# A change to a kernel

A Trainium2 kernel in Tile for eight cores. Each change is traced through the code before it is run; then its result is given, and at the end why.

## The inputs

From the reference program:

~~~python
D_MODEL = 1024
BATCH = 1
SEQ = 512
DEPTH = 2
GRID_W = 64
CTX_LEN = 256
ROPE_THETA = 10000.0
NORM_EPS = 1e-6
NEG_INF = -1e30
BLOCK = 128
WINDOW = 128
A_HEADS = 8
A_KV_HEADS = 2
A_HEAD_DIM = 64
B_HEADS = 4
B_QK_DIM = 64
B_V_DIM = 2 * B_QK_DIM
A_Q_W = A_HEADS * A_HEAD_DIM
A_KV_W = A_KV_HEADS * A_HEAD_DIM
B_QK_W = B_HEADS * 2 * B_QK_DIM
B_V_W = B_HEADS * B_V_DIM
AB_Q_W = A_Q_W + B_QK_W
AB_IN_W = AB_Q_W + 2 * A_KV_W + B_QK_W + B_V_W
AB_OUT_W = A_Q_W + B_V_W
C_HEADS = 16
C_Q_LORA = 384
C_KV_LORA = 256
C_NOPE = 64
C_ROPE = 32
C_V = 64
C_IN_W = C_Q_LORA + C_KV_LORA + C_ROPE
C_OUT_W = C_HEADS * C_V
FFN_HIDDEN = ((8 * D_MODEL + 3 * 256 - 1) // (3 * 256)) * 256
N_EVEN = (DEPTH + 1) // 2
N_ODD = DEPTH // 2
F32 = jnp.float32
kernel_name = 'hybrid_dit_swa_diff_mla_prefix'
_drawn_inputs = setup_float32
def setup_float32(seed: int = 0) -> dict:
    key = jax.random.key(0)
    ks = jax.random.split(key, 20)
    def nrm(k, shape, scale):
        return jax.random.normal(k, shape, F32) * scale
    d = D_MODEL
    return {
        'x': nrm(ks[0], (BATCH, SEQ, d), 1.0),
        'c': nrm(ks[1], (BATCH, d), 1.0),
        'ctx': nrm(ks[2], (BATCH, CTX_LEN, d), 1.0),
        'c_ctx': nrm(ks[3], (d,), 1.0),
        'ada_w': nrm(ks[4], (DEPTH, d, 6 * d), 0.5 * d ** -0.5),
        'ada_b': nrm(ks[5], (DEPTH, 6 * d), 0.01),
        'norm_g': 1.0 + nrm(ks[6], (DEPTH, 4, d), 0.05),
        'ffn_w13': nrm(ks[7], (DEPTH, d, 2 * FFN_HIDDEN), d ** -0.5),
        'ffn_w2': nrm(ks[8], (DEPTH, FFN_HIDDEN, d), FFN_HIDDEN ** -0.5),
        'ab_w_in': nrm(ks[9], (N_EVEN, d, AB_IN_W), d ** -0.5),
        'ab_w_out': nrm(ks[10], (N_EVEN, AB_OUT_W, d), AB_OUT_W ** -0.5),
        'ab_sink': nrm(ks[11], (N_EVEN, A_HEADS), 0.5),
        'diff_lambda': nrm(ks[12], (N_EVEN, 4, B_QK_DIM), 0.1),
        'diff_subln_g': 1.0 + nrm(ks[13], (N_EVEN, B_V_DIM), 0.05),
        'mla_w_in': nrm(ks[14], (N_ODD, d, C_IN_W), d ** -0.5),
        'mla_q_norm_g': 1.0 + nrm(ks[15], (N_ODD, C_Q_LORA), 0.05),
        'mla_kv_norm_g': 1.0 + nrm(ks[16], (N_ODD, C_KV_LORA), 0.05),
        'mla_wq_b': nrm(ks[17], (N_ODD, C_Q_LORA, C_HEADS * (C_NOPE + C_ROPE)), C_Q_LORA ** -0.5),
        'mla_wkv_b': nrm(ks[18], (N_ODD, C_KV_LORA, C_HEADS * (C_NOPE + C_V)), C_KV_LORA ** -0.5),
        'mla_w_out': nrm(ks[19], (N_ODD, C_OUT_W, d), C_OUT_W ** -0.5),
    }
def setup_float32(seed=0):
    import zlib
    import numpy as np
    out = dict(_drawn_inputs(seed))
    spreads = {}
    factors = {'ab_sink': 55.296,
     'diff_lambda': 3.827,
     'diff_subln_g': 3.257,
     'mla_q_norm_g': 8.0,
     'mla_kv_norm_g': 3.924}
    for name, (base, spread) in spreads.items():
        noise = np.random.default_rng([zlib.crc32(name.encode()), seed]).standard_normal(out[name].shape)
        drawn = base * np.exp(spread * noise) if base else spread * noise
        out[name] = jnp.asarray(drawn.astype(out[name].dtype))
    for name, factor in factors.items():
        out[name] = (out[name] * factor).astype(out[name].dtype)
    return out
def setup_inputs():
    return {k: jnp.asarray(v).astype(jnp.bfloat16) for k, v in setup_float32(0).items()}
~~~

## The kernel

This version passes the check below. Parts that the changes do not touch are left out, as marked.

~~~python
import math
import numpy as np
import ml_dtypes
import concourse.bass as bass
import concourse.tile as tile
from concourse import mybir
ALL = ("core_a", "core_b", "hbm")
BF = mybir.dt.bfloat16
F32 = mybir.dt.float32
ACTF = mybir.ActivationFunctionType
OP = mybir.AluOpType
AX = mybir.AxisListType
G8 = [list(range(8))]
EPS = 1e-6
LAM_INIT0 = 0.8 - 0.6 * math.exp(-0.3 * 0)
def input_shard_spec():
    return {
        "c": (None, ALL),
        "c_ctx": (ALL,),
        "ada_w": (None, ALL, None),
        "ffn_w2": (None, ALL, None),
        "ab_sink": (None, ALL),
        "mla_wq_b": (None, None, ALL),
        "mla_wkv_b": (None, None, ALL),
    }
def _rot(dim):
    half, quarter = dim // 2, dim // 4
    r = np.zeros((dim, dim), np.float32)
    for b in (0, half):
        for i in range(quarter):
            r[b + i, b + quarter + i] = -1.0
            r[b + quarter + i, b + i] = 1.0
    return r
def _tables(dim):
    half, quarter = dim // 2, dim // 4
    inv = (10000.0 ** (-np.arange(0, half, 2, dtype=np.float32) / half)).astype(np.float32)
    n = np.arange(512)
    row, col = (n // 64).astype(np.float32), (n % 64).astype(np.float32)
    ang = np.zeros((dim, 512), np.float32)
    for b, pos in ((0, row), (half, col)):
        a = pos[None, :] * inv[:, None]
        ang[b:b + quarter] = a
        ang[b + quarter:b + half] = a
    return np.cos(ang), np.sin(ang)
# ... lines 45 to 48 left out
    def put(name, arr, row0=0):
        nonlocal off
        full = np.zeros((128, arr.shape[1]), np.float32)
        full[row0:row0 + arr.shape[0]] = arr
        cols[name] = (off, off + arr.shape[1])
        parts.append(full)
        off += arr.shape[1]
# ... lines 56 to 75 left out
def kernel(tc, ins, outs):
# ... lines 77 to 80 left out
    V, S, P, T = nc.vector, nc.scalar, nc.gpsimd, nc.tensor
    from contextlib import ExitStack
    es = ExitStack()
    with es:
# ... lines 85 to 89 left out
        def w1(shape, dtype=F32):
            n_w1[0] += 1
            return psum.tile(shape, dtype, tag="w1", name=f"w1_{n_w1[0]}")
        def acc():
            n_w1[0] += 1
            return pacc.tile([128, 1024], F32, tag="acc", name=f"acc_{n_w1[0]}")
        def sb(shape, name, dtype=BF, tag=None):
            return pool.tile(shape, dtype, name=name, tag=tag or name)
        K = sb([128, cdata.shape[1]], "K")
        nid = ccols["ident"][1]
        n32 = ccols["rot32"][0]
        on1024 = sb([128, 128], "on1024")
        on128 = sb([128, 128], "on128")
        on384 = sb([128, 128], "on384")
        on256 = sb([128, 128], "on256")
        ones = sb([128, 128], "ones")
        epst = sb([128, 1], "epst", F32)
        V.memset(epst[:], EPS)
        V.memset(ones[:], 1.0)
        cvb = sb([128, 2], "cvb")
        ada_sb = sb([128, 2, 6144], "ada_sb")
# ... lines 111 to 114 left out
        ET = mybir.EngineType
# ... lines 116 to 131 left out
        tok = sb([96, 1024], "tok")
        lamv = sb([128, 4, 64], "lamv")
        snk = sb([128, 1], "snk")
        win = ins["ab_w_in"][0].rearrange("(k p) n -> p k n", p=128)
# ... lines 136 to 139 left out
        def gated(gate, dmas):
            for d in dmas:
                tc.add_manual_dep(d.ins, gate.ins.name,
                                  mybir.DependencyInfo(mybir.DependencyClass.Sync, mybir.DependencyReason.DATA),
                                  reason="keep the DMA queues free for the exchange before this load")
# ... lines 145 to 156 left out
        def load_ffn(l):
            a = sb([128, 8, 704], f"w13_{l}", tag="w13")
            src = ins["ffn_w13"][l].rearrange("(k p) n -> p k n", p=128)
            b = sb([128, 3, 1024], f"w2_{l}", tag="w2")
            w13.append(a)
            w2.append(b)
            return [
                nc.sync.dma_start(out=a[:, :, 0:352], in_=src[:, :, bass.ds(pid * 352, 352)]),
                nc.sync.dma_start(out=a[:, :, 352:704], in_=src[:, :, bass.ds(pid * 352 + 2816, 352)]),
                nc.sync.dma_start(out=b[:, 0:2, :], in_=ins["ffn_w2"][l][0:256].rearrange("(k p) n -> p k n", p=128)),
                nc.sync.dma_start(out=b[0:96, 2, :], in_=ins["ffn_w2"][l][256:352])]
        def load_mid(gate):
            gated(gate, [
                nc.sync.dma_start(out=K[:, n32:], in_=cdram[:, n32:]),
                nc.sync.dma_start(out=ada_sb[:, 0, 2048:6144], in_=ins["ada_w"][0][:, 2048:6144]),
                nc.sync.dma_start(out=ada_sb[:, 1, :], in_=ins["ada_w"][1]),
                nc.sync.dma_start(out=wo[:], in_=ins["ab_w_out"][0].rearrange("(k p) n -> p k n", p=128))] + load_ffn(0))
# ... lines 174 to 179 left out
        def load_late(gate):
            gated(gate, [
                nc.sync.dma_start(out=wmi[:], in_=ins["mla_w_in"][0].rearrange("(k p) n -> p k n", p=128)),
                *[nc.sync.dma_start(out=t[:, :, h * w_:(h + 1) * w_],
                                    in_=ins[src][0].rearrange("(k p) n -> p k n", p=128)[:, :, h * st + c0:h * st + c0 + w_])
                  for t, src, st, c0, w_ in ((wqn, "mla_wq_b", 96, 0, 64), (wqr, "mla_wq_b", 96, 64, 32),
                                             (wkn, "mla_wkv_b", 128, 0, 64), (wvn, "mla_wkv_b", 128, 64, 64))
                  for h in range(2)]])
        def fold_gains():
            for t, g0, nk in ((wqn, 64, 3), (wqr, 64, 3), (wkn, 67, 2), (wvn, 67, 2)):
                V.tensor_tensor(t[:], t[:], gT[:, g0:g0 + nk].unsqueeze(2).to_broadcast([128, nk, t.shape[2]]), OP.mult)
        def kc(name, lo=0, hi=128):
            a, b = ccols[name]
            return K[lo:hi, a:b]
        ident = kc("ident")
        def exchange(pairs, **mode):
            with tc.collective(replica_groups=G8, shared_outs=[d for d, _, _ in pairs], sems=len(pairs)) as cc:
                for (d, s, pat), sem in zip(pairs, cc.sems):
                    inc = cc.remote_dma_broadcast_einops(d, s, remote_sem=sem, **{mode["kind"]: pat})
                    cc.wait_inc(sem, inc, acquire=[d])
        cv = sb([128, 2], "cv", F32)
        th = sb([128, 2], "cth", F32)
        cs = sb([128, 2], "cs")
        V.tensor_copy(cv[:], cvb[:])
        S.activation(th[:], cv[:], ACTF.Exp, scale=-1.0)
        V.tensor_scalar(th[:], th[:], 1.0, None, OP.add)
        V.reciprocal(th[:], th[:])
        V.tensor_tensor(cs[:], cv[:], th[:], OP.mult)
        adaT = sb([128, 96, 2], "adaT", F32)
        adab = sb([128, 96], "adab", F32)
        gT = sb([128, 70], "gT", F32)
        def ada_mm(b0, b1, tag):
            n = b1 - b0
            ps = w1([128, n, 2])
            for i in range(n):
                b = b0 + i
                T.matmul(ps[:, i, :], lhsT=ada_sb[:, b // 48, (b % 48) * 128:(b % 48 + 1) * 128], rhs=cs[:],
                         start=True, stop=True)
            mine = sb([128, n * 2], f"adam{tag}", F32)
            cp = V.tensor_copy(mine[:], ps[:].rearrange("p a b -> p (a b)"))
            every = sb([128, 8, n * 2], f"adae{tag}", F32, tag="hx0")
            exchange([(every[:], mine[:], "R p f -> S p R f")], kind="repeat")
            return every, cp
        def ada_sum(every, b0, b1, tag, e0):
            n = b1 - b0
            tmp = sb([128, n * 2], f"adas{tag}", F32)
            V.tensor_reduce(tmp[:], every[:, :, (b0 - e0) * 2:(b1 - e0) * 2].rearrange("p r f -> p f r"), AX.X, OP.add)
            V.tensor_tensor(adaT[:, b0:b1, :], tmp[:].rearrange("p (a b) -> p a b", b=2),
                            adab[:, b0:b1].unsqueeze(2).to_broadcast([128, n, 2]), OP.add)
        CG, XG = (0, 32, 1), (32, 64, 0)
        X = sb([128, 8, 96], "X", F32)
        def own_tokens():
            xp = w1([128, 8, 96], BF)
            for k in range(8):
                T.transpose(xp[:, k, :], tok[:, k * 128:(k + 1) * 128], ident[0:96, 0:96])
            V.tensor_copy(X[:], xp[:])
        def ada(l, i):
            return adaT[:, l * 48 + i * 8:l * 48 + i * 8 + 8, :]
        def gvec(l, i):
            return gT[:, (l * 4 + i) * 8:(l * 4 + i) * 8 + 8].unsqueeze(2).to_broadcast([128, 8, 2])
        def make_mod(l, norm, scale_i, name):
            t = sb([128, 8, 2], name, F32)
            V.scalar_tensor_tensor(t[:], ada(l, scale_i), 1.0, gvec(l, norm), OP.add, OP.mult)
            return t
        def make_gate(l, norm, gate_i, name):
            t = sb([128, 8, 2], name, F32)
            V.tensor_tensor(t[:], ada(l, gate_i), gvec(l, norm), OP.mult)
            return t
        def bc(col2, j, w):
            return col2[:, :, j:j + 1].to_broadcast([128, 8, w])
        cnt = [0]
        def rsqrt(r, ps, eps_n=1.0):
            S.activation(r, ps, ACTF.Ln, bias=epst[:], scale=eps_n)
            S.activation(r, r, ACTF.Exp, scale=-0.5)
        def rb(r, w, n=8):
            return r.unsqueeze(1).to_broadcast([128, n, w])
        wq0 = nc.sync.dma_start(out=wqk[:, :, 0:64], in_=win[:, :, bass.ds(pid * 64, 64)])
        ev_a, cp_a = ada_mm(0, 16, "a")
        load_qkv(cp_a)
        qT = {u: sb([128, 768], f"q{u}") for u in "AB"}
        kT = {u: sb([128, 768], f"k{u}") for u in "AB"}
        vA = sb([128, 6, 128], "vA")
        vB = sb([128, 6, 128], "vB")
        q2 = [sb([128, 512], f"mq{h}") for h in range(2)]
        k2 = [sb([128, 768], f"mk{h}") for h in range(2)]
        gated(cp_a, [
            nc.gpsimd.dma_start(out=snk[:], in_=ins["ab_sink"][0:1, :].to_broadcast([128, 1])),
            nc.gpsimd.dma_start(out=lamv[:], in_=ins["diff_lambda"][0:1].to_broadcast([128, 4, 64])),
            *[P.memset(t[64:128, :], v_) for u in "AB" for t, v_ in ((qT[u], 0.0), (kT[u], 1.0))], P.memset(vA[:], 1.0),
            P.memset(on1024[:], 1.0 / 1024), P.memset(on128[:], 1.0 / 128), P.memset(on384[:], 1.0),
            P.memset(on256[:], 1.0 / 256),
            *[P.memset(t[h][96:128, :], v_) for h in range(2) for t, v_ in ((q2, 0.0), (k2, 1.0))]])
        hx = sb([128, 8, 512], "hx0")
        hc = sb([128, 8, 256], "hc0", tag="hg0")
        ss = sb([128, 6], "ss", F32)
        rr = sb([128, 6], "rr", F32)
        dg = sb([128, 6, 128], "dg")
        def sumsq(n, eng):
            jk = sb([128, 1024], f"jk{n}", tag=f"part{n % 3}")
            if eng is V:
                V.scalar_tensor_tensor(jk[:], xt[:, n, :], 1.0, xt[:, n, :], OP.mult, OP.mult, accum_out=ss[:, n:n + 1])
            else:
                S.activation(jk[:], xt[:, n, :], ACTF.Square, accum_out=ss[:, n:n + 1])
        def diags(lo, hi):
            S.activation(rr[:, lo:hi], ss[:, lo:hi], ACTF.Ln, bias=epst[:], scale=1.0 / 1024)
            S.activation(rr[:, lo:hi], rr[:, lo:hi], ACTF.Exp, scale=-0.5)
            for n in range(lo, hi):
                V.tensor_scalar(dg[:, n, :], ident, rr[:, n:n + 1], None, OP.mult)
        def normed(dst, lo, hi, j, k, eng):
            ps = w1([128, (hi - lo) * 128])
            for n in range(lo, hi):
                T.matmul(ps[:, (n - lo) * 128:(n - lo + 1) * 128], lhsT=xt[:, n, k * 128:(k + 1) * 128],
                         rhs=dg[:, n, :], start=True, stop=True)
            if eng is S:
                return S.activation(dst[:, k, :], ps[:], ACTF.Identity, scale=mod0[:, k, j:j + 1],
                                    bias=adaT[:, k, j:j + 1])
            return V.tensor_scalar(dst[:, k, :], ps[:], mod0[:, k, j:j + 1], adaT[:, k, j:j + 1], OP.mult, OP.add)
        sumsq(0, S)
        sumsq(1, V)
        gp = w1([128, 96], BF)
        T.transpose(gp[:, 0:96], adab_r[:], ident[0:96, 0:96])
        gp2 = w1([128, 96], BF)
        T.transpose(gp2[:, 0:70], g_r[:], ident[0:70, 0:70])
        sumsq(2, S)
        sumsq(3, V)
        diags(0, 4)
        V.tensor_copy(adab[:], gp[:, 0:96])
        V.tensor_copy(gT[:], gp2[:, 0:70])
        ada_sum(ev_a, 0, 16, "a", 0)
        mod0 = make_mod(0, 0, 1, "mod00")
        aq, ak = acc(), acc()
        for i in range(7):
            T.matmul(aq[:, 0:512], lhsT=xt[:, 0, 0:128], rhs=xt[:, 0, 0:512], start=True, stop=True)
        def qk_mm(k, h, lo, hi):
            for a_, c0 in ((aq, 0), (ak, 128)):
                T.matmul(a_[:, lo:hi], lhsT=wqk[:, k, c0:c0 + 128], rhs=h[:, k, :], start=(k == 0), stop=(k == 7))
# ... lines 316 to 327 left out
        for a_, c0 in ((aq, 0), (ak, 128)):
            raw = sb([128, 512], f"raw{c0}", tag="raw" if c0 == 0 else "qr")
            S.copy(raw[:], a_[:, 0:512])
            raws.append(raw)
        last = None
        for k in range(8):
# ... lines 334 to 337 left out
        load_mid(last)
        for k in (5, 6, 7):
            qk_mm(k, hc, 512, 768)
        prs = []
        for raw in raws:
            pr = w1([128, 512])
            T.matmul(pr[:], lhsT=kc("rot64"), rhs=raw[:], start=True, stop=True)
            prs.append(pr)
        rots = []
        for dst, raw, pr, a_, c0 in ((qT, raws[0], prs[0], aq, 0), (kT, raws[1], prs[1], ak, 128)):
            t1 = sb([128, 512], f"rp1{c0}", tag=f"rp1{c0}")
            t2 = sb([128, 512], f"rp2{c0}", tag=f"rp2{c0}")
            P.tensor_tensor(t1[:], raw[:], kc("cos64"), OP.mult)
            V.tensor_tensor(t2[:], pr[:], kc("sin64"), OP.mult)
            V.tensor_tensor(dst["A"][0:64, 0:512], t1[0:64, :], t2[0:64, :], OP.add)
            S.copy(dst["A"][0:64, 512:768], a_[0:64, 512:768])
            S.copy(dst["B"][0:64, 512:768], a_[64:128, 512:768])
            rots.append((dst["B"][0:64, 0:512], t1, t2))
        for d, t1, t2 in rots:
            V.tensor_tensor(d, t1[64:128, :], t2[64:128, :], OP.add)
        for j in range(6):
            pv = w1([128, 192])
            for k in range(8):
                lt = hx[:, k, j * 128:(j + 1) * 128] if j < 4 else hc[:, k, (j - 4) * 128:(j - 3) * 128]
                T.matmul(pv[:], lhsT=lt, rhs=wv[:, k, :], start=(k == 0), stop=(k == 7))
            S.copy(vA[:, j, 0:64], pv[:, 0:64])
            S.copy(vB[:, j, :], pv[:, 64:192])
        snk32 = sb([128, 1], "snk32", F32)
        V.tensor_copy(snk32[:], snk[:])
        nsnk = sb([128, 1], "nsnk", F32)
        V.tensor_scalar(nsnk[:], snk32[:], -8.0, None, OP.mult)
        snkrow = sb([65, 128], "snkrow")
        P.memset(snkrow[:], 0.0)
        P.memset(snkrow[:, 64:128], 1.0)
        lt = sb([128, 2, 64], "lt", F32)
        V.tensor_tensor(lt[:], lamv[:].rearrange("p (a b) d -> p a b d", b=2)[:, :, 0, :],
                        lamv[:].rearrange("p (a b) d -> p a b d", b=2)[:, :, 1, :], OP.mult)
        ls = sb([128, 2], "ls", F32)
        V.tensor_reduce(ls[:], lt[:], AX.X, OP.add)
        le = sb([128, 2], "le", F32)
        S.activation(le[:], ls[:], ACTF.Exp)
        nlam = sb([128, 1], "nlam", F32)
        V.tensor_tensor(nlam[:], le[:, 1:2], le[:, 0:1], OP.subtract)
        V.tensor_scalar(nlam[:], nlam[:], -LAM_INIT0, None, OP.add)
        sg = sb([128, 1], "sg", F32)
        V.tensor_scalar(sg[:], gT[:, 69:70], 1.0 - LAM_INIT0, None, OP.mult)
        def window(n):
            return max(n - 1, 0), min(n + 1, 3)
        nms = {}
        for u in "AB":
            nms[u] = sb([128, 6, 2], f"nm{u}", F32)
            P.memset(nms[u][:], 3.0e38)
        def max_step(u, i):
            q, kk, nm = qT[u], kT[u], nms[u]
            if i < 4:
                n = i
                lo, hi = window(n) if u == "A" else (0, 3)
                wdt = (hi - lo + 1) * 128
                ps = w1([128, 512])
                side = [b for b in range(lo, hi + 1) if b != n] if u == "A" else []
                for x_, b in enumerate(side):
                    T.matmul(ps[:, (b - lo) * 128:(b - lo + 1) * 128], lhsT=ident,
                             rhs=kc("mge") if b < n else kc("mle"), start=(x_ == 0), stop=False,
                             skip_group_check=True)
                T.matmul(ps[:, 0:wdt], lhsT=q[:, n * 128:(n + 1) * 128], rhs=kk[:, lo * 128:(hi + 1) * 128],
                         start=(not side), stop=True, skip_group_check=bool(side))
                V.tensor_reduce(nm[:, n, 0:1], ps[:, 0:wdt], AX.X, OP.max, negate=True)
            else:
                ps = w1([128, 2, 256])
                for j in range(2):
                    n = (i - 4) * 2 + j
                    T.matmul(ps[:, j, :], lhsT=q[:, n * 128:(n + 1) * 128], rhs=kk[:, 512:768],
                             start=True, stop=True)
                V.tensor_reduce(nm[:, (i - 4) * 2:(i - 4) * 2 + 2, 1:2], ps[:], AX.X, OP.max, negate=True)
        def max_min(u):
            nmb = sb([128, 6], f"nmb{u}")
            nm = nms[u]
            if u == "A":
                nmf = sb([128, 6], f"nmf{u}", F32)
                V.tensor_tensor(nmf[:], nm[:, :, 0], nm[:, :, 1], OP.min)
                V.tensor_scalar(nmb[:], nmf[:], nsnk[:], None, OP.min)
            else:
                V.tensor_tensor(nmb[:], nm[:, :, 0], nm[:, :, 1], OP.min)
            return nmb
        def max_rows(u, nmb):
            q = qT[u]
            pr1 = w1([128, 512])
            for n in range(4):
                T.matmul(pr1[64:65, n * 128:(n + 1) * 128], lhsT=nmb[:, n:n + 1], rhs=ident, start=True, stop=True)
            S.copy(q[64:65, 0:512], pr1[64:65, :])
            pr2 = w1([128, 512])
            for n in range(4, 6):
                T.matmul(pr2[64:65, (n - 4) * 128:(n - 3) * 128], lhsT=nmb[:, n:n + 1], rhs=ident, start=True, stop=True)
            S.copy(q[64:65, 512:768], pr2[64:65, 0:256])
        ptn = [0]
        def inv(o, d):
            S.activation(o, d, ACTF.Ln)
            S.activation(o, o, ACTF.Exp, scale=-1.0)
        def expT(ps, w, scale):
            ptn[0] += 1
            pt = sb([128, 512], f"pt{ptn[0]}", tag=f"pt{ptn[0] % 4}")
            S.activation(pt[:, 0:w], ps, ACTF.Exp, scale=scale)
            return pt
        def scores(u, j, part):
            q, kk = qT[u], kT[u]
            ps = w1([128, 512])
            lo, hi = {"x": (0, 4), "c": (4, 6), "w": (window(j)[0], window(j)[1] + 1) if j < 4 else None}[part]
            wdt = (hi - lo) * 128
            side = [b for b in range(lo, hi) if b != j] if part == "w" else []
            for i, b in enumerate(side):
                T.matmul(ps[:, (b - lo) * 128:(b - lo + 1) * 128], lhsT=ident,
                         rhs=kc("mle") if b > j else kc("mge"), start=(i == 0), stop=False, skip_group_check=True)
            T.matmul(ps[:, 0:wdt], lhsT=kk[:, j * 128:(j + 1) * 128], rhs=q[:, lo * 128:hi * 128],
                     start=not side, stop=True, skip_group_check=bool(side))
            return expT(ps[:, 0:wdt], wdt, 0.125), lo * 128, hi * 128
        def out_mm(o, lhsT, p, start, stop):
            pt, lo, hi = p
            T.matmul(o[:, lo:hi], lhsT=lhsT, rhs=pt[:, 0:hi - lo], start=start, stop=stop, skip_group_check=True)
        def spread(at, o, rec, lo, hi):
            V.tensor_tensor(at[lo:hi, :, 32:96], o[lo:hi, 0:512].rearrange("p (s f) -> p s f", s=8),
                            rec[lo:hi, 0:512].rearrange("p (s f) -> p s f", s=8), OP.mult)
            V.tensor_tensor(at[lo:hi, :, 0:32], o[lo:hi, 512:768].rearrange("p (s f) -> p s f", s=8),
                            rec[lo:hi, 512:768].rearrange("p (s f) -> p s f", s=8), OP.mult)
        for i in range(7):
            max_step("A", i)
        nmbA = max_min("A")
        max_step("B", 0)
        max_step("B", 1)
        max_rows("A", nmbA)
        stA = [(4, "x"), (4, "c"), (5, "c"), (0, "w"), (1, "w"), (2, "w"), (3, "w"), (5, "x")]
        oA = acc()
        psk = sb([65, 768], "psk")
        prev = []
        for i, (j, part) in enumerate(stA):
            p = scores("A", j, part)
            if i < 5:
                max_step("B", i + 2)
            if i == 3:
                S.activation(psk[64:65, :], qT["A"][64:65, :], ACTF.Exp, scale=0.125, bias=snk32[64:65, :])
            if i == 4:
                nmbB = max_min("B")
            if i == 5:
                max_rows("B", nmbB)
                T.matmul(oA[:, 0:512], lhsT=snkrow[64:65, :], rhs=psk[64:65, 0:512], start=False, stop=False,
                         skip_group_check=True)
                T.matmul(oA[:, 512:768], lhsT=snkrow[64:65, :], rhs=psk[64:65, 512:768], start=False, stop=True,
                         skip_group_check=True)
            prev.append((i, j, p))
            if len(prev) > 1:
                i_, j_, p_ = prev.pop(0)
                out_mm(oA, vA[:, j_, :], p_, i_ in (0, 1), False)
        pB = [scores("B", 4, "c"), scores("B", 5, "c")]
        i_, j_, p_ = prev.pop(0)
        out_mm(oA, vA[:, j_, :], p_, False, True)
        atA = sb([64, 8, 96], "atA")
        recA = sb([64, 768], "recA", F32)
        numA = sb([64, 768], "numA", F32, tag="psk2")
        S.activation(recA[:], oA[64:128, 0:768], ACTF.Ln)
        V.tensor_copy(numA[:], oA[0:64, 0:768])
        oB = acc()
        out_mm(oB, vB[:, 4, :], pB[0], True, False)
        out_mm(oB, vB[:, 5, :], pB[1], False, True)
        dB = acc()
        stB = [(0, "x"), (1, "x"), (2, "x"), (3, "x"), (4, "x"), (5, "x")]
        prev = []
        for i, (j, part) in enumerate(stB):
            p = scores("B", j, part)
            if i == 1:
                S.activation(recA[:], recA[:], ACTF.Exp, scale=-1.0)
                spread(atA, numA, recA, 0, 64)
                rA = sb([64, 8, 96], "rA")
                exchange([(rA[:], atA[:], "R p S f -> S p R f")], kind="rearrange")
                out_mm(dB, ones[:], pB[0], True, False)
                out_mm(dB, ones[:], pB[1], False, True)
            prev.append((i, j, p))
            if len(prev) > 1:
                i_, j_, p_ = prev.pop(0)
                out_mm(oB, vB[:, j_, :], p_, i_ == 0, False)
                out_mm(dB, ones[:], p_, i_ == 0, False)
        recB = sb([128, 768], "recB", F32)
        inv(recB[:, 512:768], dB[:, 512:768])
        i_, j_, p_ = prev.pop(0)
        out_mm(dB, ones[:], p_, False, True)
        out_mm(oB, vB[:, j_, :], p_, False, True)
        atB = sb([128, 8, 96], "atB")
        inv(recB[:, 0:512], dB[:, 0:512])
        V.tensor_tensor(atB[:, :, 0:32], oB[:, 512:768].rearrange("p (s f) -> p s f", s=8),
                        recB[:, 512:768].rearrange("p (s f) -> p s f", s=8), OP.mult)
        V.tensor_tensor(atB[:, :, 32:96], oB[:, 0:512].rearrange("p (s f) -> p s f", s=8),
                        recB[:, 0:512].rearrange("p (s f) -> p s f", s=8), OP.mult)
        rB = sb([128, 8, 96], "rB")
        exchange([(rB[:], atB[:], "R p S f -> S p R f")], kind="rearrange")
        ev_b, _ = ada_mm(16, 96, "b")
        own_tokens()
        rA2 = sb([128, 4, 96], "rA2")
        rAv = rA[:].rearrange("p (a b) f -> p a b f", b=2)
        S.copy(rA2[0:64], rAv[:, :, 0, :])
        V.tensor_copy(rA2[64:128], rAv[:, :, 1, :])
        def warm(n):
            ps = w1([128, 512])
            for _ in range(n):
                T.matmul(ps[:], lhsT=ident, rhs=K[:, 0:512], start=True, stop=True)
        MT = [(0, 128), (128, 128), (256, 96)]
        def ffn_bias(l, cls):
            shf = sb([128, 8, 2], f"shf{l}", tag="shf")
            V.tensor_copy(shf[:], ada(l, 3))
            bt = sb([128, 2, 3], f"fb{l}", F32, tag="fb")
            yield bt
            ps = w1([128, 2, 3])
            for g in range(2):
                for mi, (m0, ms) in enumerate(MT):
                    for k in range(8):
                        T.matmul(ps[0:ms, g, mi:mi + 1], lhsT=w13[l][:, k, g * 352 + m0:g * 352 + m0 + ms],
                                 rhs=shf[:, k, cls:cls + 1], start=(k == 0), stop=(k == 7))
                yield
            V.tensor_copy(bt[:, :, 0:2], ps[:, :, 0:2])
            V.tensor_copy(bt[0:96, :, 2:3], ps[0:96, :, 2:3])
            yield
        y0 = acc()[:].rearrange("p (m f) -> p m f", m=8)
        def out_proj(hs, src):
            for m in range(8):
                for h in hs:
                    T.matmul(y0[:, m, 0:96], lhsT=wo[:, h, m * 128:(m + 1) * 128], rhs=src[:, h % 4, :],
                             start=(h == 0 and m % 4 == 0), stop=(h == 7), skip_group_check=True)
        out_proj(range(4), rA2)
        dO = sb([128, 4, 96], "dO", F32)
        dsq = sb([128, 4, 96], "dsq")
        drs = sb([128, 4, 96], "drs", F32, tag="psk2")
        dn = sb([128, 4, 96], "dn")
        rBv = rB[:].rearrange("p (h m) f -> p h m f", m=2)
        V.scalar_tensor_tensor(dO[:], rBv[:, :, 1, :], nlam[:], rBv[:, :, 0, :], OP.mult, OP.add)
        S.activation(dsq[:], dO[:], ACTF.Square)
        ps = w1([128, 4, 96])
        T.matmul(ps[:], lhsT=on128[:], rhs=dsq[:], start=True, stop=True)
        ada_sum(ev_b, 16, 40, "b", 16)
        bias0 = ffn_bias(0, 1)
        bt0 = next(bias0)
        warm(4)
        S.activation(drs[:], ps[:], ACTF.Ln, bias=epst[:])
        S.activation(drs[:], drs[:], ACTF.Exp, scale=-0.5)
        V.scalar_tensor_tensor(dn[:], dO[:], sg[:], drs[:], OP.mult, OP.mult)
        out_proj(range(4, 8), dn)
        gate01 = make_gate(0, 1, 2, "gate01")
        mod02 = make_mod(0, 2, 4, "mod02")
        v2 = sb([128, 6, 2, 128], "v2", tag="hx0")
        step_gate = [None]
        def load_ffn1(gate):
            gated(gate, [nc.sync.dma_start(out=wmo[:], in_=ins["mla_w_out"][0].rearrange("(k p) n -> p k n", p=128))]
                  + load_ffn(1))
        FG = [(0, 32, 1), (32, 32, 0), (64, 32, 0)]
        swap = [False]
        def lnexp_set():
            S.preload_act_table_set("natural_log_exp_and_others")
        def rsq(r, ps, scale=1.0):
            if swap[0]:
                lnexp_set()
            S.activation(r, ps, ACTF.Ln, bias=epst[:], scale=scale)
            S.activation(r, r, ACTF.Exp, scale=-0.5)
        def post(name, gi, ys, gate, stat, mod=None, shift=None, h=None):
            t0, w, j = FG[gi]
# ... lines 598 to 601 left out
            for y, k0 in ys():
                n = y.shape[1]
                S.activation(sq[:, k0:k0 + n, :], y, ACTF.Square)
                step_gate[0] = V.tensor_tensor(t[:, k0:k0 + n, :], y, gate[:, k0:k0 + n, j:j + 1].to_broadcast([128, n, w]),
                                               OP.mult)
# ... lines 607 to 612 left out
            if mod is None:
                V.tensor_tensor(h, x, t[:], OP.add)
                yield
                return
            V.tensor_tensor(x, x, t[:], OP.add)
            yield
            sq2 = sb([128, 8, 32], f"sr{name}", tag=f"sqg{gi}")
            u = h if shift is None else sb([128, 8, 32], f"u{name}", F32, tag=f"tg{gi}")[:]
            S.activation(sq2[:], x, ACTF.Square)
            V.tensor_tensor(u, x, bc(mod, j, w), OP.mult)
            yield
# ... lines 624 to 629 left out
            V.tensor_tensor(u, u, rb(r[:, 1, :], w), OP.mult)
            V.tensor_tensor(h, u, bc(shift, j, w), OP.add)
            yield
        def step(*gens):
            live = False
            for g in gens:
                try:
                    next(g)
                    live = True
                except StopIteration:
                    pass
            return live
        evn = [0]
        hid, part, rcs = {}, {}, {}
        def gather_g(l, gi, src):
            h = sb([128, 8, 8, 32], f"hg{l}{gi}", tag=f"hg{gi}")
            exchange([(h[:], src, "R p k f -> S p R k f")], kind="repeat")
            return h
        def ffn_chain(name, gi, ys, gate, stat, mod, u, r2):
            yield from post(name, gi, ys, gate, stat, mod, None, u)
            yield
            rsq(r2, stat[1])
            yield
        def gather_u(l, gi, u, r2):
            h = sb([128, 8, 8, 32], f"hg{l}{gi}", tag=f"hg{gi}")
            rg = sb([128, 8, 32], f"rg{l}{gi}", F32, tag="rgat")
            exchange([(h[:], u, "R p k f -> S p R k f"), (rg[:], r2, "R p f -> S p R f")], kind="repeat")
            return h, rg
        def ffn_in(l, gi, h, mi, rg=None, bt=None):
            wa = w13[l]
            if mi == 0:
                hid[gi] = sb([128, 3, 256], f"hid{l}{gi}", tag=f"hid{gi % 2}")
            m0, ms = MT[mi]
            pg = w1([128, 2, 8, 32])
            evn[0] += 1
            tt = sb([128, 256], f"tt{evn[0]}", F32, tag=f"tt{evn[0] % 2}")
            ga, up = (pg[0:ms, g].rearrange("p a b -> p (a b)") for g in range(2))
            first = None
            for g in range(2):
                for k in range(8):
                    i = T.matmul(pg[0:ms, g], lhsT=wa[:, k, g * 352 + m0:g * 352 + m0 + ms], rhs=h[:, :, k, :],
                                 start=(k == 0), stop=(k == 7))
                    first = first or i
                if g == 0:
                    yield first
            if rg is None:
                S.activation(tt[0:ms], ga, ACTF.Silu)
                V.tensor_tensor(hid[gi][0:ms, mi, :], tt[0:ms], up, OP.mult)
                yield first
                return
            ta, tu = (sb([128, 256], f"t{c}{evn[0]}", F32, tag=f"t{c}{mi}") for c in "au")
            rr = rg[0:ms].rearrange("p a b -> p (a b)")
            V.tensor_tensor(ta[0:ms], ga, rr, OP.mult)
            V.tensor_tensor(tu[0:ms], up, rr, OP.mult)
            yield first
            S.activation(ta[0:ms], ta[0:ms], ACTF.Silu, bias=bt[0:ms, 0, mi:mi + 1])
            V.scalar_tensor_tensor(hid[gi][0:ms, mi, :], tu[0:ms], bt[0:ms, 1, mi:mi + 1], ta[0:ms], OP.add, OP.mult)
            yield first
        def ffn_out(l, gi):
            wb = w2[l]
            pt_ = part[gi] = sb([128, 8, 8, 32], f"part{l}{gi}", tag=f"part{gi}")
            for mp in range(4):
                py = w1([128, 2, 8, 32])
                for mm in range(2):
                    m = mp * 2 + mm
                    for mi, (m0, ms) in enumerate(MT):
                        T.matmul(py[:, mm].rearrange("p a b -> p (a b)"), lhsT=wb[0:ms, mi, m * 128:(m + 1) * 128],
                                 rhs=hid[gi][0:ms, mi, :], start=(mi == 0), stop=(mi == 2))
                dst = pt_[:, :, 2 * mp:2 * mp + 2, :].rearrange("p s m f -> p m s f")
                if mp % 2:
                    S.copy(dst, py[:])
                else:
                    V.tensor_copy(dst, py[:])
# ... lines 703 to 708 left out
        def fold(gi, y):
            rc = rcs[gi]
            for r in range(8):
                T.matmul(y.rearrange("p a b -> p (a b)"), lhsT=ident,
                         rhs=rc[:, r].rearrange("p m f -> p (m f)"), start=(r == 0), stop=(r == 7))
            return [(y, 0)]
        dmy = sb([1, 2], "dmy", F32)
        def touch(func, src):
            S.activation(dmy[0:1, 0:1], src, func)
        def run(gen, *between):
            last = None
            for v in gen:
                last = v
                step(*between)
            return last
        def enter_ffn(l, first, rest, hs, bias, bt):
            r2f = sb([128, 32], f"r2f{l}", F32, tag="r2f")
            chain0 = first(r2f[:])
            step(chain0)
            warm(2)
            step(chain0)
            step(bias)
            warm(2)
            step(chain0)
            step(chain0)
            warm(1)
            step(chain0, *rest)
            step(bias)
# ... lines 737 to 739 left out
            step(*rest)
            warm(2)
            step(*rest)
            step(*rest)
# ... lines 744 to 749 left out
            hg = {g: gather_g(l, g, t) for g, t in hs[1:]}
            touch(ACTF.Silu, hs[-1][1][0:1, 7, 31:32])
            step(f[1])
            step(f[1])
            step(f[0])
            step(f[2])
            step(f[2])
            step(f[1])
            step(f[2])
            return hg
        h2 = [sb([128, 8, 32], f"h2{g}", tag=f"h{g}")[:] for g in range(3)]
        cps = acc()
        hgs = enter_ffn(
            0, lambda r2: ffn_chain("a0", 0, lambda: [(y0[:, :, 0:32], 0)], gate01, (cps[:, 0:32], cps[:, 32:64]), mod02, h2[0], r2),
            [post(f"a{g}", g, (lambda t0=FG[g][0]: [(y0[:, :, t0:t0 + 32], 0)]), gate01,
                  (cps[:, g * 64:g * 64 + 32], cps[:, g * 64 + 32:g * 64 + 64]), mod02, ada(0, 3), h2[g]) for g in (1, 2)],
            list(enumerate(h2)), bias0, bt0)
        run(ffn_in(0, 1, hgs[1], 0))
        ada_sum(ev_b, 40, 96, "c", 16)
        gate03 = make_gate(0, 3, 5, "gate03")
        mod10 = make_mod(1, 0, 1, "mod10")
        sh = sb([128, 8, 2], "shb")
        V.tensor_copy(sh[:], ada(1, 0))
        gate11 = make_gate(1, 1, 2, "gate11")
        mod12 = make_mod(1, 2, 4, "mod12")
        gate13 = make_gate(1, 3, 5, "gate13")
        V.memset(v2[:, :, :, 64:128], 1.0)
        run(ffn_out(0, 0))
        run(ffn_in(0, 1, hgs[1], 1))
        load_late(run(ffn_in(0, 1, hgs[1], 2)))
        latA = sb([128, 5, 2, 8, 32], "latA", tag="wqk")
        latC = sb([128, 2, 8, 32], "latC")
        krE = sb([32, 3, 8, 32], "krE")
        bW = sb([128, 6, 2], "bW", F32)
        def shift_latents():
            ps = w1([128, 6, 2])
            for m in range(6):
                n = 128 if m < 5 else 32
                for k in range(8):
                    T.matmul(ps[0:n, m, :], lhsT=wmi[:, k, m * 128:m * 128 + n], rhs=sh[:, k, :], start=(k == 0), stop=(k == 7))
            V.tensor_copy(bW[:, 0:5, :], ps[:, 0:5, :])
            V.tensor_copy(bW[0:32, 5, :], ps[0:32, 5, :])
        def scale_shift(gi, pl, pk, st2, sq, krs):
            w, cls = FG[gi][1:]
            r2 = sb([128, 32], f"r2{gi}", F32)
            lt = sb([128, 5, 32], f"lt{gi}", F32, tag=f"tg{gi}")
            rsq(r2[:], st2)
            V.tensor_tensor(lt[:], pl, rb(r2[:], w, 5), OP.mult)
            V.tensor_tensor(lt[:], lt[:], bW[:, 0:5, cls:cls + 1].to_broadcast([128, 5, w]), OP.add)
            S.activation(sq[:], lt[:], ACTF.Square)
            krt = sb([32, 32], f"krt{gi}", F32)
            V.tensor_tensor(krt[:], pk, r2[0:32, :], OP.mult)
            V.tensor_scalar(krs[:], krt[:], bW[0:32, 5, cls:cls + 1], None, OP.add)
            return lt
        def latents(gi, u, ps, st2):
            t0, w, cls = FG[gi]
# ... lines 806 to 816 left out
            if st2 is None:
                lt = pl
                S.activation(sq[:, m0:5, :], pl[:, m0:5, :], ACTF.Square)
                V.tensor_copy(krs[:], pk)
            else:
                lt = scale_shift(gi, pl, pk, st2, sq, krs)
            yield
            st = ps[:, 192:256].rearrange("p (a f) -> p a f", a=2)
# ... lines 825 to 833 left out
            if gi:
                rsq(r[:, 0, :], st[:, 0, :], 1.0 / 384)
            V.tensor_tensor(lat[:, 3:5, :], lt[:, 3:5, :], rb(r[:, 1, :], w, 2), OP.mult)
            if gi:
                V.tensor_tensor(lat[:, 0:3, :], lt[:, 0:3, :], rb(r[:, 0, :], w, 3), OP.mult)
            yield
            dst = latA[:, :, gi - 1, :, :] if gi else latC[:]
# ... lines 841 to 845 left out
        def tail0(gi):
            ps = acc() if gi == 2 else shared
            o = 256 if gi == 1 else 0
            yf = ps[:, o:o + 256].rearrange("p (m f) -> p m f", m=8)
            ps = ps[:, 512 + o:768 + o]
            yield from post(f"b{gi}", gi, lambda: fold(gi, yf), gate03, (ps[:, 0:32], ps[:, 224:256]), mod10,
                            None if gi else ada(1, 0), h3[gi][:])
            yield from latents(gi, h3[gi], ps, ps[:, 224:256] if gi else None)
# ... lines 854 to 890 left out
        SC = 96 ** -0.5
        KC = {0: 256, 1: 0, 2: 512}
        QC = {1: 0, 2: 256}
        def rope32(src, n, g, dsts, name):
            pr = w1([128, 512])
            T.matmul(pr[0:n, 0:256], lhsT=K[0:n, ccols["rot32"][0]:ccols["rot32"][0] + n], rhs=src, start=True, stop=True)
            t1 = sb([64, 256], f"rr1{name}", tag=f"rr1{name[0]}")
            t2 = sb([64, 256], f"rr2{name}", tag=f"rr2{name[0]}")
            c0, s0 = (ccols[x_][0] + QC[g] for x_ in ("cos32", "sin32"))
            P.tensor_tensor(t1[0:n, :], src, K[0:n, c0:c0 + 256], OP.mult)
# ... lines 901 to 905 left out
        def lat_of(g, k):
            return latA[:, 3 + k, g - 1, :, :] if g else latC[:, k, :, :]
# ... lines 908 to 914 left out
                qr = sb([64, 256], f"qr{g}", tag="qr")
# ... lines 916 to 950 left out
        def mmax_early(h):
            for n in range(2):
                ps = w1([128, 512])
                T.matmul(ps[:], lhsT=q2[h][:, n * 128:(n + 1) * 128], rhs=k2[h][:, 0:512], start=True, stop=True)
                V.tensor_reduce(nm2[h][:, n, 0:1], ps[:], AX.X, OP.max, negate=True)
                yield
# ... lines 957 to 967 left out
        def chain(*gens):
            for g in gens:
                yield from g
# ... lines 971 to 993 left out
        def mrow(h):
            nmb = sb([128, 4], f"mnmb{h}")
            V.tensor_tensor(nmb[:], nm2[h][:, :, 0], nm2[h][:, :, 1], OP.min)
            pr1 = w1([128, 512])
            for n in range(4):
                T.matmul(pr1[96:97, n * 128:(n + 1) * 128], lhsT=nmb[:, n:n + 1], rhs=ident, start=True, stop=True,
                         tile_position=(0, 96))
            S.copy(q2[h][96:97, :], pr1[96:97, :])
        om = {}
        def mexp(h, j):
            ps = w1([128, 512])
            T.matmul(ps[:], lhsT=k2[h][:, j * 128:(j + 1) * 128], rhs=q2[h][:], start=True, stop=True)
            return expT(ps[:], 512, SC)
        def mpv(h, j, pt):
            if j == 0:
                om[h] = acc()
            T.matmul(om[h][:, 0:512], lhsT=v2[:, j, h, :], rhs=pt[:], start=(j == 0), stop=(j == 5))
        at2 = sb([128, 8, 64], "at2", tag="atB")
        def mfin(h):
            rec = sb([64, 512], f"mrec{h}", F32, tag="recA" if h == 0 else "psk2")
            if h == 0:
                V.reciprocal(rec[:], om[h][64:128, 0:512])
            else:
                inv(rec[:], om[h][64:128, 0:512])
            V.tensor_tensor(at2[h * 64:(h + 1) * 64].rearrange("p s (g f) -> p g s f", g=2),
                            om[h][0:64, 0:512].rearrange("p (g s f) -> p g s f", g=2, s=8),
                            rec[:].rearrange("p (g s f) -> p g s f", g=2, s=8), OP.mult)
# ... lines 1021 to 1032 left out
        prev = None
# ... lines 1034 to 1044 left out
        prev = p
# ... lines 1046 to 1109 left out
~~~

## The check

Each version is built for the chip and then run in the instruction-level simulator with its race detector on. The run must end, and the outputs must be finite and agree with the reference within bounds. A version can fail by a data race, a semaphore race, a deadlock, NaN or inf, wrong values, a read of memory that it has not written, or a refusal by the build. The simulator fills memory that was never written with NaN and refuses most reads of bytes that still belong to an earlier tile. Tile gives a tile its slot at its first write; tiles of one tag take their slots in the order in which the code first writes them, while other ready work may be reordered; a deadlock over slots is found when the kernel is built.

## Change 1, to the kernel above

~~~diff
--- before.py
+++ after.py
@@ -208,7 +208,7 @@
         adaT = sb([128, 96, 2], "adaT", F32)
         adab = sb([128, 96], "adab", F32)
         gT = sb([128, 70], "gT", F32)
-        def ada_mm(b0, b1, tag):
+        def ada_mm(b0, b1, tag, etag="hx0"):
             n = b1 - b0
             ps = w1([128, n, 2])
             for i in range(n):
@@ -217,7 +217,7 @@
                          start=True, stop=True)
             mine = sb([128, n * 2], f"adam{tag}", F32)
             cp = V.tensor_copy(mine[:], ps[:].rearrange("p a b -> p (a b)"))
-            every = sb([128, 8, n * 2], f"adae{tag}", F32, tag="hx0")
+            every = sb([128, 8, n * 2], f"adae{tag}", F32, tag=etag)
             exchange([(every[:], mine[:], "R p f -> S p R f")], kind="repeat")
             return every, cp
         def ada_sum(every, b0, b1, tag, e0):
@@ -353,15 +353,19 @@
             S.copy(dst["A"][0:64, 512:768], a_[0:64, 512:768])
             S.copy(dst["B"][0:64, 512:768], a_[64:128, 512:768])
             rots.append((dst["B"][0:64, 0:512], t1, t2))
-        for d, t1, t2 in rots:
-            V.tensor_tensor(d, t1[64:128, :], t2[64:128, :], OP.add)
-        for j in range(6):
+        def warm(n):
+            ps = w1([128, 512])
+            for _ in range(n):
+                T.matmul(ps[:], lhsT=ident, rhs=K[:, 0:512], start=True, stop=True)
+        def v_mm(j):
             pv = w1([128, 192])
             for k in range(8):
                 lt = hx[:, k, j * 128:(j + 1) * 128] if j < 4 else hc[:, k, (j - 4) * 128:(j - 3) * 128]
                 T.matmul(pv[:], lhsT=lt, rhs=wv[:, k, :], start=(k == 0), stop=(k == 7))
             S.copy(vA[:, j, 0:64], pv[:, 0:64])
             S.copy(vB[:, j, :], pv[:, 64:192])
+        for j in range(2):
+            v_mm(j)
         snk32 = sb([128, 1], "snk32", F32)
         V.tensor_copy(snk32[:], snk[:])
         nsnk = sb([128, 1], "nsnk", F32)
@@ -369,18 +373,6 @@
         snkrow = sb([65, 128], "snkrow")
         P.memset(snkrow[:], 0.0)
         P.memset(snkrow[:, 64:128], 1.0)
-        lt = sb([128, 2, 64], "lt", F32)
-        V.tensor_tensor(lt[:], lamv[:].rearrange("p (a b) d -> p a b d", b=2)[:, :, 0, :],
-                        lamv[:].rearrange("p (a b) d -> p a b d", b=2)[:, :, 1, :], OP.mult)
-        ls = sb([128, 2], "ls", F32)
-        V.tensor_reduce(ls[:], lt[:], AX.X, OP.add)
-        le = sb([128, 2], "le", F32)
-        S.activation(le[:], ls[:], ACTF.Exp)
-        nlam = sb([128, 1], "nlam", F32)
-        V.tensor_tensor(nlam[:], le[:, 1:2], le[:, 0:1], OP.subtract)
-        V.tensor_scalar(nlam[:], nlam[:], -LAM_INIT0, None, OP.add)
-        sg = sb([128, 1], "sg", F32)
-        V.tensor_scalar(sg[:], gT[:, 69:70], 1.0 - LAM_INIT0, None, OP.mult)
         def window(n):
             return max(n - 1, 0), min(n + 1, 3)
         nms = {}
@@ -458,14 +450,27 @@
                             rec[lo:hi, 0:512].rearrange("p (s f) -> p s f", s=8), OP.mult)
             V.tensor_tensor(at[lo:hi, :, 0:32], o[lo:hi, 512:768].rearrange("p (s f) -> p s f", s=8),
                             rec[lo:hi, 512:768].rearrange("p (s f) -> p s f", s=8), OP.mult)
-        for i in range(7):
-            max_step("A", i)
+        max_step("A", 4)
+        max_step("A", 5)
+        v_mm(2)
+        max_step("A", 0)
+        max_step("A", 1)
+        v_mm(3)
+        max_step("A", 2)
+        max_step("A", 3)
+        v_mm(4)
+        max_step("A", 6)
+        v_mm(5)
         nmbA = max_min("A")
+        for d, t1, t2 in rots:
+            V.tensor_tensor(d, t1[64:128, :], t2[64:128, :], OP.add)
+        max_rows("A", nmbA)
         max_step("B", 0)
         max_step("B", 1)
-        max_rows("A", nmbA)
         stA = [(4, "x"), (4, "c"), (5, "c"), (0, "w"), (1, "w"), (2, "w"), (3, "w"), (5, "x")]
         oA = acc()
+        lt = sb([128, 2, 64], "lt", F32)
+        ls = sb([128, 2], "ls", F32)
         psk = sb([65, 768], "psk")
         prev = []
         for i, (j, part) in enumerate(stA):
@@ -476,8 +481,13 @@
                 S.activation(psk[64:65, :], qT["A"][64:65, :], ACTF.Exp, scale=0.125, bias=snk32[64:65, :])
             if i == 4:
                 nmbB = max_min("B")
+                V.tensor_tensor(lt[:], lamv[:].rearrange("p (a b) d -> p a b d", b=2)[:, :, 0, :],
+                                lamv[:].rearrange("p (a b) d -> p a b d", b=2)[:, :, 1, :], OP.mult)
+                V.tensor_reduce(ls[:], lt[:], AX.X, OP.add)
             if i == 5:
+                warm(4)
                 max_rows("B", nmbB)
+                own_tokens()
                 T.matmul(oA[:, 0:512], lhsT=snkrow[64:65, :], rhs=psk[64:65, 0:512], start=False, stop=False,
                          skip_group_check=True)
                 T.matmul(oA[:, 512:768], lhsT=snkrow[64:65, :], rhs=psk[64:65, 512:768], start=False, stop=True,
@@ -491,52 +501,62 @@
         out_mm(oA, vA[:, j_, :], p_, False, True)
         atA = sb([64, 8, 96], "atA")
         recA = sb([64, 768], "recA", F32)
-        numA = sb([64, 768], "numA", F32, tag="psk2")
         S.activation(recA[:], oA[64:128, 0:768], ACTF.Ln)
-        V.tensor_copy(numA[:], oA[0:64, 0:768])
         oB = acc()
         out_mm(oB, vB[:, 4, :], pB[0], True, False)
         out_mm(oB, vB[:, 5, :], pB[1], False, True)
         dB = acc()
-        stB = [(0, "x"), (1, "x"), (2, "x"), (3, "x"), (4, "x"), (5, "x")]
-        prev = []
-        for i, (j, part) in enumerate(stB):
-            p = scores("B", j, part)
-            if i == 1:
+        rA = sb([64, 8, 96], "rA")
+        pB2 = []
+        pairs = {}
+        for j in range(6):
+            p = scores("B", j, "x")
+            if j:
+                out_mm(oB, vB[:, j - 1, :], pB2[-1], j == 1, False)
+            if j in (1, 3):
+                pairs[j] = sb([128, 512], f"pair{j}", tag="raw" if j == 1 else "qr")
+                V.tensor_tensor(pairs[j][:], pB2[-1][0][:], p[0][:], OP.add)
+            pB2.append(p)
+            if j == 1:
                 S.activation(recA[:], recA[:], ACTF.Exp, scale=-1.0)
-                spread(atA, numA, recA, 0, 64)
-                rA = sb([64, 8, 96], "rA")
+                spread(atA, oA, recA, 0, 64)
                 exchange([(rA[:], atA[:], "R p S f -> S p R f")], kind="rearrange")
+            if j == 3:
                 out_mm(dB, ones[:], pB[0], True, False)
                 out_mm(dB, ones[:], pB[1], False, True)
-            prev.append((i, j, p))
-            if len(prev) > 1:
-                i_, j_, p_ = prev.pop(0)
-                out_mm(oB, vB[:, j_, :], p_, i_ == 0, False)
-                out_mm(dB, ones[:], p_, i_ == 0, False)
+                out_mm(dB, ones[:], (pairs[1], 0, 512), True, False)
+            if j == 4:
+                out_mm(dB, ones[:], (pairs[3], 0, 512), False, False)
+            if j == 5:
+                out_mm(dB, ones[:], pB2[4], False, False)
+        prev = [(5, 5, pB2[5])]
         recB = sb([128, 768], "recB", F32)
         inv(recB[:, 512:768], dB[:, 512:768])
         i_, j_, p_ = prev.pop(0)
         out_mm(dB, ones[:], p_, False, True)
         out_mm(oB, vB[:, j_, :], p_, False, True)
         atB = sb([128, 8, 96], "atB")
-        inv(recB[:, 0:512], dB[:, 0:512])
+        rA2 = sb([128, 4, 96], "rA2")
+        rAv = rA[:].rearrange("p (a b) f -> p a b f", b=2)
+        for b_ in range(2):
+            V.tensor_copy(rA2[b_ * 64:(b_ + 1) * 64], rAv[:, :, b_, :])
+        S.activation(recB[:, 0:512], dB[:, 0:512], ACTF.Ln)
+        for c in range(2):
+            S.activation(recB[:, c * 256:(c + 1) * 256], recB[:, c * 256:(c + 1) * 256], ACTF.Exp, scale=-1.0)
         V.tensor_tensor(atB[:, :, 0:32], oB[:, 512:768].rearrange("p (s f) -> p s f", s=8),
                         recB[:, 512:768].rearrange("p (s f) -> p s f", s=8), OP.mult)
-        V.tensor_tensor(atB[:, :, 32:96], oB[:, 0:512].rearrange("p (s f) -> p s f", s=8),
-                        recB[:, 0:512].rearrange("p (s f) -> p s f", s=8), OP.mult)
+        for c in range(2):
+            V.tensor_tensor(atB[:, c * 4:c * 4 + 4, 32:96], oB[:, c * 256:(c + 1) * 256].rearrange("p (s f) -> p s f", s=4),
+                            recB[:, c * 256:(c + 1) * 256].rearrange("p (s f) -> p s f", s=4), OP.mult)
         rB = sb([128, 8, 96], "rB")
         exchange([(rB[:], atB[:], "R p S f -> S p R f")], kind="rearrange")
-        ev_b, _ = ada_mm(16, 96, "b")
-        own_tokens()
-        rA2 = sb([128, 4, 96], "rA2")
-        rAv = rA[:].rearrange("p (a b) f -> p a b f", b=2)
-        S.copy(rA2[0:64], rAv[:, :, 0, :])
-        V.tensor_copy(rA2[64:128], rAv[:, :, 1, :])
-        def warm(n):
-            ps = w1([128, 512])
-            for _ in range(n):
-                T.matmul(ps[:], lhsT=ident, rhs=K[:, 0:512], start=True, stop=True)
+        le = sb([128, 2], "le", F32)
+        S.activation(le[:], ls[:], ACTF.Exp)
+        nlam = sb([128, 1], "nlam", F32)
+        V.tensor_tensor(nlam[:], le[:, 1:2], le[:, 0:1], OP.subtract)
+        V.tensor_scalar(nlam[:], nlam[:], -LAM_INIT0, None, OP.add)
+        sg = sb([128, 1], "sg", F32)
+        V.tensor_scalar(sg[:], gT[:, 69:70], 1.0 - LAM_INIT0, None, OP.mult)
         MT = [(0, 128), (128, 128), (256, 96)]
         def ffn_bias(l, cls):
             shf = sb([128, 8, 2], f"shf{l}", tag="shf")
@@ -559,6 +579,8 @@
                 for h in hs:
                     T.matmul(y0[:, m, 0:96], lhsT=wo[:, h, m * 128:(m + 1) * 128], rhs=src[:, h % 4, :],
                              start=(h == 0 and m % 4 == 0), stop=(h == 7), skip_group_check=True)
+        ev_b, _ = ada_mm(16, 40, "b")
+        ev_c, _ = ada_mm(40, 96, "c", "part0")
         out_proj(range(4), rA2)
         dO = sb([128, 4, 96], "dO", F32)
         dsq = sb([128, 4, 96], "dsq")
@@ -765,7 +787,7 @@
                   (cps[:, g * 64:g * 64 + 32], cps[:, g * 64 + 32:g * 64 + 64]), mod02, ada(0, 3), h2[g]) for g in (1, 2)],
             list(enumerate(h2)), bias0, bt0)
         run(ffn_in(0, 1, hgs[1], 0))
-        ada_sum(ev_b, 40, 96, "c", 16)
+        ada_sum(ev_c, 40, 96, "c", 40)
         gate03 = make_gate(0, 3, 5, "gate03")
         mod10 = make_mod(1, 0, 1, "mod10")
         sh = sb([128, 8, 2], "shb")
~~~

### Trace

1. The hunks, in order.
- `ada_mm` gains `etag`, and the tag of `every` becomes `etag`.
- The rotated-B adds leave their place; `warm` and `v_mm` are defined early; only `v_mm(0)` and `v_mm(1)` run there.
- The `lt`/`ls`/`le`/`nlam`/`sg` block is removed and re-created later in two parts.
- The `max_step("A", ...)` calls are reordered and mixed with `v_mm(2..5)`; the rotated-B adds and `max_rows("A")` follow, then B steps 0 and 1.
- In the A loop, i=4 gains `lt`, `ls`; i=5 gains `warm(4)` and `own_tokens()`.
- `numA` goes; `spread` reads PSUM `oA`; the B loop uses bf16 `pairs` (tags `raw`, `qr`) and later `dB` matmuls.
- `rA2` moves before `atB`; the reciprocal and the last multiply are split in two.
- `ada_mm` is split into 16..40 (`hx0`) and 40..96 (`part0`); the later `ada_sum` reads `ev_c` with base 40.

2. Split of the ada exchange. For "b", n=24: `mine` is [128,48], `every` is [128,8,48] F32 = 1536 B. `ada_sum(ev_b, 16, 40, "b", 16)` slices 0:48. For "c", n=56: `every` is [128,8,112] F32 = 3584 B, and `ada_sum(ev_c, 40, 96, "c", 40)` slices 0:112. `ps` is at most 448 B of a bank. `adamb` plus `adamc` totals 192+448 = 640 B, the same as the old 160 floats. `adasc` keeps its name. Indices agree.

3. Does `part0` hold something live? Its earlier tiles are `jk0` and `jk3`, whose only accessor is the square in `sumsq`. The next one is `part00` of `ffn_out(0, 0)`, at 4096 B, so the slot is not enlarged. That call is printed after `ada_sum(ev_c, ...)`, the last reader. The order jk0, jk3, adaec, part00 is consistent. For `hx0`: ev_a, hx, ev_b, v2; hx's last readers are `v_mm(0..3)`, before the exchange, and v2's memset follows `ada_sum(ev_b, 16, 40, ...)`. Each new exchange names its destination in `shared_outs` and gets its own semaphore and `cc.wait_inc`. Closed by those lines.

4. Reordered A maxima. Steps 4 and 5 write `nm[:,0:2,1]` and `nm[:,2:4,1]`; steps 0..3 write column 0 of n=0..3; step 6 writes `nm[:,4:6,1]`. Column 0 of n=4,5 keeps the 3.0e38 memset. `max_min("A")` follows all seven. `max_rows("A")` writes row 64 of `qT["A"]` after all A maxima read it as zero. The rotated-B adds, which write `dst["B"][0:64, 0:512]`, now precede `max_step("B", 0)`, their first reader. B steps 2..6 run at i=0..4, `max_min("B")` at i=4, `max_rows("B")` at i=5. All six v tiles precede `out_mm(oA, ...)`. Row values are complete before every read.

5. `own_tokens()` at i=5. Are `tok`'s bytes loaded? The line that loads `tok` is left out. Between the new and old call sites no loader is called: `load_mid(last)` is earlier, and `load_late` is later than both. The move therefore does not pass a visible load. `xp` is [128,8,96] BF = 1536 B in a w1 bank. `warm` reads `K[:, 0:512]`, which Tile orders behind any load of it.

6. `spread(atA, oA, recA, 0, 64)`: one input is PSUM, the other SBUF, so the rule in the Trainium skill's PSUM page of at most one PSUM tensor input to VectorE holds. `oA[0:64]` is complete after the final `out_mm(oA, ..., False, True)`. The accumulator `oA` now lives until j=1. The number of pacc slots is left out. With two, `dB` needs `oA`'s slot; `dB`'s first write is at j=3, later in the code than `spread`, and `spread` needs only `recA`, so no cycle.

7. B loop values. j=0: pB2=[p0]. j=1: `oB` takes p0 with start, pair1 = p0+p1. j=2: `oB` takes p1. j=3: `oB` takes p2, pair3 = p2+p3; `dB` columns 512:768 take pB[0] with start and pB[1]; columns 0:512 take pair1 with start. j=4: `oB` p3, `dB` pair3. j=5: `oB` p4, `dB` p4. After: p5 to both. Each j counts once in `dB`. Columns 0:512 and 512:768 of F32 lie in different banks, so the two starts clear separate bits. Rounding a pair to bf16 costs about 0.2 percent of a denominator term. The tags `raw` and `qr` are free once the rope products have read `raw`; sizes match at 1024 B.

8. Slots of pt. Do pB[0] and pB[1], held until j=3, jam the four tags? Stage A uses pt1..pt8; pB is pt9 (tag pt1) and pt10 (pt2); j=0..5 are pt11 (pt3), pt12 (pt0), pt13 (pt1), pt14 (pt2), pt15 (pt3), pt16 (pt0). If one slot serves each tag, pt13 at j=2 needs pt9, whose last reader is the `dB` matmul written at j=3. In plain code order on TensorE, `out_mm(oB, vB[:, 2, :], ...)` reads pt13 ahead of that matmul, and a fixed queue would lock.

9. That fixed queue is not what the build does: ready work may be reordered, and only first writes within one tag keep code order. The matmul `out_mm(dB, ones[:], pB[0], True, False)` needs pt9, `ones` and `dB`'s slot, which needs `spread`, which needs the Ln and Exp of `recA`. None needs pt13 or a w1 bank. It is ready while pt13's exp waits. The same holds for pB[1] and pt14. After that, pt15 needs pt11 (read by `oB` and pair1 at j=1), and pt16 needs pt12 (pair1 at j=1, `oB` at j=2). The dependence graph is acyclic; the scheduler can place the `dB` matmuls ahead. The residual risk is in that placement.

10. Tail. `rA2` waits on the A exchange, which every core sends from `atA` with no need of any core's B result, so its place before `atB` makes no cross-core cycle. The halves: c=0 covers s=0..3 and columns 0:256, c=1 s=4..7 and 256:512; f=64, matching `atB[:, c*4:c*4+4, 32:96]`. `le`, `nlam` and `sg` are written before `dO` and `dn` read them; `ls` is written at i=4. `rA2` is written before `out_proj(range(4), rA2)`.

11. Space. `psk2` loses `numA` (3072 B), `part0`, `raw` and `qr` do not grow, and the ada tiles balance. No growth to total.

12. Weighing: values, shapes and lifetimes agree. The riskiest new access is the write of pt13 over pt9's slot at j=2; it is closed by `out_mm(dB, ones[:], pB[0], True, False)` depending on nothing behind it, so it can be scheduled first. A build deadlock there is the main alternative. The forecast is a pass.

Verdict before the run: it passes the check (chance of passing: 79 in 100).

### Result

The version deadlocked.

~~~text
concourse.bass_interp.DeadlockException: Deadlock detected!
Tile pt13_673 (needed by I-674, InstActivation from kernel.py::431) is waiting for a slot of tag 'pt1' of pool 'sb' (bufs=1); all of that tag's slots are held by pt9_638.
If the tiles on a line above must be live at the same time, raise bufs= for their tag or give some of them another tag.
Core 0, ins I-679, InstActivation from kernel.py::431 deadlocked waiting for instruction I-674, InstActivation from kernel.py::431 to start in instruction I-679
Core 0, ins I-680, InstMatmult from kernel.py::447 deadlocked waiting for instruction I-674, InstActivation from kernel.py::431 to complete in instruction I-680
Core 0, ins I-682, InstTensorTensor from kernel.py::518 deadlocked waiting for instruction I-674, InstActivation from kernel.py::431 to complete in instruction I-682
Core 0, ins I-682, InstTensorTensor from kernel.py::518 deadlocked waiting for instruction I-679, InstActivation from kernel.py::431 to complete in instruction I-682
Core 0, ins I-683, InstMatmult from kernel.py::447 deadlocked waiting for instruction I-680, InstMatmult from kernel.py::447 to start in instruction I-683
Core 0, ins I-684, InstMatmult from kernel.py::447 deadlocked waiting for instruction I-683, InstMatmult from kernel.py::447 to start in instruction I-684
Core 0, ins I-687, InstMatmult from kernel.py::442 deadlocked waiting for instruction I-685, InstMatmult from kernel.py::447 to start in instruction I-687
Core 0, ins I-689, InstActivation from kernel.py::431 deadlocked waiting for instruction I-687, InstMatmult from kernel.py::442 to complete in instruction I-689
Core 0, ins I-689, InstActivation from kernel.py::431 deadlocked waiting for instruction I-679, InstActivation from
~~~

## Trying a fix

Step 8 found the lock: `pt13_673` wants tag `pt1`, held by `pt9_638`. I-683, likely the `pB[0]` matmul into `dB`, waits for I-680, which needs I-674. Step 9's reordering never happened. Both `pB` matmuls must precede pt13's consumer; `j == 1`, after `spread`, supplies this without extra space.

~~~diff
--- before.py
+++ after.py
@@ -522,7 +522,7 @@
                 spread(atA, oA, recA, 0, 64)
                 exchange([(rA[:], atA[:], "R p S f -> S p R f")], kind="rearrange")
-            if j == 3:
                 out_mm(dB, ones[:], pB[0], True, False)
                 out_mm(dB, ones[:], pB[1], False, True)
+            if j == 3:
                 out_mm(dB, ones[:], (pairs[1], 0, 512), True, False)
             if j == 4:
~~~

The last readers of pt9 and pt10 now stand before pt13 and pt14. They need only `ones`, the two exps and the slot that `spread` frees, all written earlier. pt15 and pt16 replace pt11 and pt12, last read at `j` 1 and 2. Space and sums stay the same, and the `dB` starts stay in separate banks. The remaining risk is a second fault in the moved A steps, `own_tokens()` or the `part0` exchange, which the deadlock would have hidden. Chance of passing: 85 in 100.

The patched version passed the check.

The pass confirms that the two `pB` reads at `j == 1` end the ring and that the rest of change 1 builds with them; it was not run on a chip. The patch cures the fault and gives up the delay of these two matmuls to j=3. "Both `pB` matmuls must precede pt13's consumer" is too strong: `pB[1]` holds pt10, which pt14 needs, and separate tags for the `pB` tiles would also end the ring if the space allows them. That `dB` takes the slot that `spread` frees rests on two `acc` slots, which step 6 assumes; the lines that make `pacc` are left out.

## Why change 1 failed

Reordering did not lift the `pB[0]` matmul over the earlier `oB` matmul on TensorE that waits for pt13; the first run's message shows this start order, with I-683 waiting for I-680 to start. So where TensorE's order is fixed, as the message shows here, and TensorE makes the last read of a single-slot tile, that read has to be written ahead of any TensorE instruction that waits for the tile that takes its slot. Before the change, both `dB` reads of `pB` stood at `i == 1`, and pt13 was first used after them.

On a chip. The build stops while the instructions are being ordered, so no program exists and nothing reaches a chip.

The trace in hindsight. Step 9 went wrong. Step 8 had the exact ring, with correct tile numbers, but step 9 dismissed it: "That fixed queue is not what the build does". It took permission to reorder ready work as a guarantee that the `dB` matmul would pass the stalled `oB` matmul on TensorE. An acyclic data graph was treated as sufficient.

The printed code showed the danger, given one slot for each tag (the message prints `bufs=1`) and a fixed order on TensorE: four rotating `pt` tags, `pB` held across four new tiles (pt11 to pt14), and the release printed after a use of pt13. Step 12 repeats the error, calling the access closed.

The patched version passed, so no second fault was hidden from the check.

To carry over. When a change delays the last read of a tile on a rotating single-slot tag, and the reading engine's instruction order is fixed, count to the next tile of that tag and check that the releasing read is written before any instruction on its own engine that needs that next tile, directly or through other instructions. On such an engine, do not count on reordering to lift the release over it.
